# A change to a kernel

A Trainium2 kernel in Tile. Each change is traced through the code before it is run; then its result is given, and at the end why.

## The inputs

From the reference program:

~~~python
D_MODEL = 2048
BATCH = 1
SEQ = 512
DEPTH = 1
CHUNK = 64
LEFT_CHUNKS = 8
BAND = LEFT_CHUNKS + 1
N_HEADS = 16
HEAD_DIM = 64
ATTN_WIDTH = N_HEADS * HEAD_DIM
MAX_REL = 128
POOL_WINDOWS = (2, 4, 8, 16)
N_POOL_GROUPS = len(POOL_WINDOWS)
POOL_WIDTH = D_MODEL // 2
POOL_GROUP = POOL_WIDTH // N_POOL_GROUPS
IN_WIDTH = 3 * ATTN_WIDTH + POOL_WIDTH + 2 * D_MODEL
D_FF = ((8 * D_MODEL + 3 * 256 - 1) // (3 * 256)) * 256
EPS = 1e-6
NEG_INF = -1e30
kernel_name = "hybrid_chunk_attn_pool_gated_block"
_drawn_inputs = setup_inputs
def setup_inputs(seed: int = 0) -> dict:
    key = jax.random.key(seed)
    ks = jax.random.split(key, 16)
    f32 = jnp.float32
    def nrm(k, shape, fan_in):
        return jax.random.normal(k, shape, f32) * (fan_in ** -0.5)
    def gain(k, shape):
        return 1.0 + 0.02 * jax.random.normal(k, shape, f32)
    return {
        "x": jax.random.normal(ks[0], (BATCH, SEQ, D_MODEL), f32),
        "norm_mix": gain(ks[1], (DEPTH, D_MODEL)),
        "w_in": nrm(ks[2], (DEPTH, D_MODEL, IN_WIDTH), D_MODEL),
        "rel_bias": 0.1 * jax.random.normal(ks[3], (DEPTH, N_HEADS, 2 * MAX_REL + 1), f32),
        "pool_w": nrm(ks[4], (DEPTH, N_POOL_GROUPS, POOL_GROUP, POOL_GROUP), POOL_GROUP),
        "pool_scale": gain(ks[5], (DEPTH, POOL_WIDTH)),
        "w_branch_a": nrm(ks[6], (DEPTH, ATTN_WIDTH, D_MODEL), ATTN_WIDTH),
        "w_branch_b": nrm(ks[7], (DEPTH, POOL_WIDTH, D_MODEL), POOL_WIDTH),
        "w_out": nrm(ks[8], (DEPTH, D_MODEL, D_MODEL), D_MODEL),
        "norm_ffn": gain(ks[9], (DEPTH, D_MODEL)),
        "w_gate_up": nrm(ks[10], (DEPTH, D_MODEL, 2 * D_FF), D_MODEL),
        "w_down": nrm(ks[11], (DEPTH, D_FF, D_MODEL), D_FF),
        "norm_final": gain(ks[12], (D_MODEL,)),
    }
def setup_inputs(seed=0):
    import zlib
    import numpy as np
    out = dict(_drawn_inputs(seed))
    spreads = {}
    factors = {'norm_mix': 5.199,
     'rel_bias': 8.0,
     'pool_scale': 5.705,
     'norm_ffn': 14.193,
     'norm_final': 8.448}
    for name, (base, spread) in spreads.items():
        noise = np.random.default_rng([zlib.crc32(name.encode()), seed]).standard_normal(out[name].shape)
        drawn = base * np.exp(spread * noise) if base else spread * noise
        out[name] = __import__('jax').numpy.asarray(drawn.astype(out[name].dtype))
    for name, factor in factors.items():
        out[name] = (out[name] * factor).astype(out[name].dtype)
    return out
~~~

## The kernel

This version passes the check below. Parts that the changes do not touch are left out, as marked.

~~~python
import math
from collections import deque
from contextlib import ExitStack
import concourse.bass as bass
import concourse.tile as tile
from concourse import mybir
from concourse._compat import with_exitstack
from concourse.masks import make_identity
F32 = mybir.dt.float32
F32R = mybir.dt.float32r
AF = mybir.ActivationFunctionType
ALU = mybir.AluOpType
# ... lines 13 to 16 left out
MAX_REL = 128
WINDOWS = (2, 4, 8, 16)
N_SLOTS = 31
N_SLOTS_B = 16
KU = 4
CU = 256
AHEAD = 3
# ... lines 24 to 37 stand in the diff
    tc: tile.TileContext,
    x: bass.AP,
    norm_mix: bass.AP,
    w_in: bass.AP,
# ... lines 42 to 52 left out
):
    nc = tc.nc
    _, S, D = x.shape
    NT = S // P
    KD = D // P
    H = rel_bias.shape[1]
    AW = w_branch_a.shape[1]
    DH = AW // H
    KA = AW // P
    PWID = w_branch_b.shape[1]
    KB = PWID // P
    F = w_down.shape[1]
# ... lines 65 to 80 left out
    xhl = xtiles.enter_context(tc.tile_pool(name="xhl", bufs=2 * KD, side="right"))
# ... lines 82 to 85 left out
    def slot(dt=F32, name="t", pool=None):
        serial[0] += 1
        if pool is not None:
            return pool.tile([P, 512], dt, tag="b", name=f"{name}_{serial[0]}")
        return slots.tile([P, 512], dt, tag="t", name=f"{name}_{serial[0]}")
    def bank(kind):
        serial[0] += 1
        return psum.tile([P, 512], F32, tag=kind, name=f"ps{kind}_{serial[0]}", bufs=3 if kind == "d" else 5)
    mm = nc.tensor.matmul
# ... lines 95 to 109 left out
    def load_to(n):
        while state["load"] < min(n, len(units)):
# ... lines 112 to 116 left out
    def hi_to(n):
        while state["hi"] < min(n, len(units)):
# ... lines 119 to 122 left out
            nc.scalar.activation(hi_t[i][:, :m], raw_t[i][:, :m], AF.Copy)
            state["hi"] += 1
    def lo_to(n):
        while state["lo"] < min(n, len(units)):
# ... lines 127 to 130 left out
            nc.vector.tensor_tensor(lo_t[i][:, :m], raw_t[i][:, :m], hi_t[i].bitcast(F32)[:, :m], op=ALU.subtract)
            del raw_t[i]
            state["lo"] += 1
    def next_unit():
        i = state["use"]
        state["use"] += 1
        ready = i + (SPLIT if i >= len(FIRST_CUTS) else 2)
        hi_to(ready)
        if i < len(FIRST_CUTS):
            lo_to(ready)
# ... lines 141 to 145 left out
    active, waiting, later = [], deque(), []
    since = [99]
    spacing = [6]
    def step():
        now, later[:] = list(later), []
        for fn in now:
            fn()
        since[0] += 1
        if waiting and since[0] >= spacing[0]:
            active.append(waiting.popleft())
            since[0] = 0
        for g in list(active):
            if next(g, "end") == "end":
                active.remove(g)
        for n in behind:
            lo_to(n)
            load_to(n + AHEAD)
        behind.clear()
    def drain():
        while active or waiting or later:
            step()
    def product(ps, wh, wl, ah, al, start, stop):
        mm(ps, wl, ah, start=start, stop=False)
        mm(ps, wh, ah, start=False, stop=False)
        mm(ps, wh, al, start=False, stop=stop)
    def panel(nk, ah, al, evac, before=None, kind="d"):
        banks = [bank(kind), bank(kind)]
        k0, half = 0, 0
# ... lines 174 to 187 left out
    def split(src, name, scale=None, pool=None):
# ... lines 189 to 204 left out
    for i in range(NB):
        for part in range(3):
            add_panel(w_in, KD, part * AW + i * CU, cuts=FIRST_CUTS if i == part == 0 else None)
    u_order = list(reversed(range(PWID // CU)))
    for i in u_order:
        add_panel(w_in, KD, 3 * AW + i * CU)
# ... lines 211 to 215 left out
    grow = const1.tile([KD, P], F32, name="grow")
    grow2 = const1.tile([KD + KB, P], F32, name="grow2")
# ... lines 218 to 224 left out
    warm = slot(mybir.dt.bfloat16, "warm")
    slots.tile([P, PAD_SLOTS], F32, tag="pad3", name="pad3", bufs=1)
    nc.vector.memset(warm, 0.0)
    ones = slot(F32, "ones")[:, :P]
    nc.vector.memset(ones, 1.0)
    nc.scalar.activation(ones, ones, AF.Copy)
    BW = 640
    rb_sb = slot(F32, "rb")[:H]
    nc.gpsimd.dma_start(rb_sb[:, 0:2 * MAX_REL + 1], rel_bias[0])
    nc.gpsimd.dma_start(grow2[0:KD], norm_ffn.rearrange("o (k p) -> (o k) p", p=P))
    nc.gpsimd.dma_start(grow2[KD:], pool_scale.rearrange("o (k p) -> (o k) p", p=P))
    w_ps = bank("d")
    for _ in range(WARM):
        mm(w_ps, warm[:, :P], warm, start=True, stop=True)
    gains = const.tile([P, 2 * KD + KB], F32, name="gains")
    g_ps = bank("a")
    nc.tensor.transpose(g_ps[:, :KD], grow, ident[:KD, :KD])
    nc.vector.tensor_copy(gains[:, :KD], g_ps[:, :KD])
    xt_dram = [tc.dram_tile([P, 512], F32, name=f"xt{k}_dram") for k in range(KD)]
    XH, XL = [None] * KD, [None] * KD
    def turn_x(k):
        c = max(c for c, (f0, n) in enumerate(x_cols) if f0 <= k * P)
        j = k * P - x_cols[c][0]
        ps = bank("a")
# ... lines 249 to 251 left out
        xt = slot(F32, "xt")
        g = gains[:, k:k + 1]
        nc.scalar.activation(XH[k], ps, AF.Copy, scale=g)
        nc.scalar.activation(xt, ps, AF.Copy, scale=g)
        nc.vector.tensor_tensor(XL[k], xt, XH[k].bitcast(F32), op=ALU.subtract)
        nc.gpsimd.dma_start(xt_dram[k], xt)
# ... lines 258 to 262 left out
    def squares(c):
        for t in range(NT):
            nc.vector.tensor_tensor_reduce(out=junk[:, :x_cols[c][1]], in0=xn[c][:, t], in1=xn[c][:, t], scale=1.0,
                                           scalar=0.0, op0=ALU.mult, op1=ALU.add, accum_out=ssq[:, t, c:c + 1])
            if t % 2:
                yield
    def row_rstd(ss, y, a, tmp):
        nc.vector.tensor_reduce(a, ss, axis=AX.X, op=ALU.add)
        nc.vector.tensor_scalar(a, a, 1.0 / D, EPS, op0=ALU.mult, op1=ALU.add)
        nc.scalar.activation(y, a, AF.Sqrt)
        nc.vector.reciprocal(y, y)
        newton(y, a, tmp)
    def first_norm(then):
        yield
        yield
        for c in range(len(x_cols)):
            yield from squares(c)
        row_rstd(ssq, rstd, small[:, 0], small[:, 1])
        yield
        ps = bank("a")
# ... lines 283 to 285 left out
        ps = bank("a")
        nc.tensor.transpose(ps[:, :KD + KB], grow2, ident[:KD + KB, :KD + KB])
        nc.vector.tensor_copy(gains[:, KD:], ps[:, :KD + KB])
        yield
        yield from then()
    rb_dram = tc.dram_tile([H, BW], F32, name="rb_dram")
    last = 2 * MAX_REL
    nc.gpsimd.tensor_copy(rb_sb[:, last + 1:], rb_sb[:, last:last + 1].to_broadcast([H, 512 - last - 1]))
    nc.gpsimd.dma_start(rb_dram[:, :512], rb_sb)
    nc.gpsimd.dma_start(rb_dram[:, 512:], rb_sb[:, 512 - (BW - 512):])
    Q, K, KL, VS, YA = {}, {}, {}, {}, {}
    y_dram = {(b, j): tc.dram_tile([P, 512], F32, name=f"y{b}{j}_dram") for b in "ab" for j in range(KB)}
    LOHALF, HIHALF = slice(0, DH), slice(DH, 2 * DH)
    def evac_q(pair, ps):
        tmp = slot(F32, "qf")
        nc.vector.scalar_tensor_tensor(tmp, ps, 1.0 / math.sqrt(DH), r_bc, op0=ALU.mult, op1=ALU.mult)
        qa, qb = slot(F32R, "qa"), slot(F32R, "qb")
        nc.scalar.activation(qa[LOHALF], tmp[LOHALF], AF.Copy)
        nc.scalar.activation(qb[HIHALF], tmp[HIHALF], AF.Copy)
        def rest():
            nc.vector.tensor_tensor(qa[HIHALF], tmp[LOHALF], qa.bitcast(F32)[LOHALF], op=ALU.subtract)
            nc.vector.tensor_tensor(qb[LOHALF], tmp[HIHALF], qb.bitcast(F32)[HIHALF], op=ALU.subtract)
        later.append(rest)
        Q[2 * pair], Q[2 * pair + 1] = qa, qb
# ... lines 310 to 326 stand in the diff
        while k0 < KD:
            hi, lo, n = next_unit()
            for b in range(2):
                for k in range(n):
                    kk = k0 + k
                    for t in (2 * b, 2 * b + 1):
                        o = banks[b][:, (t % 2) * CU:(t % 2 + 1) * CU]
                        tok = slice(t * P, (t + 1) * P)
                        first = kk == 0 and t % 2 == 0
                        final = kk == KD - 1
                        mm(o, XH[kk][:, tok], hi[:, k], start=first, stop=False, skip_group_check=True)
                        mm(o, XH[kk][:, tok], lo[:, k], start=False, stop=False, skip_group_check=True)
                        mm(o, XL[kk][:, tok], hi[:, k], start=False, stop=final, skip_group_check=True)
                step()
                if k0 + n == KD:
# ... lines 342 to 344 left out
    def evac_v(i, t, ps, pool):
        vs = slot(F32R, "vs", pool)
# ... lines 347 to 349 left out
        nc.scalar.activation(v4[:, :, 0], p3, AF.Copy, scale=r)
        later.append(lambda: nc.vector.scalar_tensor_tensor(
            v4[:, :, 1], p3, r, v4.bitcast(F32)[:, :, 0], op0=ALU.mult, op1=ALU.subtract))
        VS[i, t] = vs
    S_AT = {3: (0, 0), 2: (1, 0), 0: (1, 384), 1: (2, 0)}
    T_AT = {0: (0, 0), 1: (1, 0), 3: (1, 384), 2: (2, 0)}
    T_LEN = (512, 512, 256)
    def attention(h):
# ... lines 358 to 364 stand in the diff
        nc.gpsimd.memset(bias[0:64, 0:64], NEG_INF)
        stat = slots.tile([P, 4, NT], F32, tag="stat", name=f"stat{h}", bufs=3)
        mx, neg, den, inv = (stat[:, n] for n in range(4))
        ps = {}
        def scores(t):
            b, c = S_AT[t]
            if c == 0:
                ps[b] = bank("a")
            n = (t + 1) * P
# ... lines 374 to 380 stand in the diff
            if c == 0:
                sc[b] = slot(F32, "sc")
            n = (t + 1) * P
            nc.vector.tensor_tensor_reduce(out=sc[b][:, c:c + n], in0=ps[b][:, c:c + n],
                                           in1=bias[:, 0:n][:, ::-1], scale=1.0, scalar=-3.0e38,
                                           op0=ALU.add, op1=ALU.max, accum_out=mx[:, t:t + 1])
# ... lines 387 to 419 left out
        def parts_h(b):
            n = T_LEN[b]
            ph[b] = slot(F32R, "ph")
            nc.scalar.activation(ph[b][:, :n], tp[b][:, :n], AF.Copy)
        def parts_l(b):
            n = T_LEN[b]
            pl[b] = slot(F32R, "pl")
            nc.vector.tensor_tensor(pl[b][:, :n], tp[b][:, :n], ph[b].bitcast(F32)[:, :n], op=ALU.subtract)
# ... lines 428 to 445 left out
        for kt in (0, 1, 2, 3):
            b, c = T_AT[kt]
            n = 512 - kt * P
            for part in (ph, pl):
                mm(o_ps[:, kt * P:], VS[i, kt][:, hh * 2 * DH:(hh + 1) * 2 * DH], part[b][:, c:c + n],
# ... lines 451 to 453 left out
        low = slot(F32, "ol")
        nc.scalar.activation(low[LOHALF], o_ps[HIHALF], AF.Copy)
        yield
        if not odd:
            YA[pair] = slot(F32, "ya")
        nc.vector.tensor_tensor(YA[pair][hi_half], o_ps[LOHALF], low[LOHALF], op=ALU.add)
        if odd:
            nc.gpsimd.dma_start(y_dram["a", pair], YA[pair])
    X_TURNS = {0: (2,), 1: (3,), 2: (4, 5), 3: (6, 7), 4: (8, 9), 5: (10, 11), 6: (12, 13), 7: (14, 15)}
    def turn_ahead(half):
        for k in X_TURNS.get(half, ()):
# ... lines 465 to 476 left out
    active.append(norm_gen)
    for i in range(NB):
        if i == 0:
            panel(KD, XH, XL, lambda oc, ps: q0.append(ps), turn_ahead, "a")
            panel(KD, XH, XL, lambda oc, ps: evac_k(oc, ps))
            for _ in norm_gen:
# ... lines 483 to 485 left out
        else:
            panel(KD, XH, XL, lambda oc, ps, i=i: evac_q(2 * i + oc, ps))
            panel(KD, XH, XL, lambda oc, ps, i=i: evac_k(2 * i + oc, ps))
# ... lines 489 to 492 left out
    def evac_u(m, ps):
        U[m] = slot(F32, "u", mid)
# ... lines 495 to 499 left out
    def pooling(g):
        w = WINDOWS[g]
        pw = slot(F32, "pw")
# ... lines 503 to 506 left out
        for j in range(2):
            u = U.pop(2 * g + j)
            prev, sh = u, 1
            while sh < w:
                s = slot(F32, "s")
                nc.vector.tensor_tensor(s[:, sh:], prev[:, sh:], prev[:, :512 - sh], op=ALU.add)
# ... lines 513 to 515 left out
            d = slot(F32, "d")
            nc.vector.scalar_tensor_tensor(d[:, w:], prev[:, w:], 1.0 / w, u[:, w:], op0=ALU.mult, op1=ALU.subtract)
            nc.vector.tensor_tensor(d[:, :w], prev[:, :w], inv_cnt[:, g, :w], op=ALU.mult)
            nc.vector.tensor_tensor(d[:, :w], d[:, :w], u[:, :w], op=ALU.subtract)
# ... lines 520 to 524 left out
        for e in range(2):
# ... lines 526 to 531 left out
            yb = slot(F32, "yb")
            nc.scalar.activation(yb, ps, AF.Copy, scale=gains[:, 2 * KD + m:2 * KD + m + 1])
            nc.gpsimd.dma_start(y_dram["b", m], yb)
            yield
    late = ctx.enter_context(ExitStack())
    pools = {}
    righted = ctx.enter_context(ExitStack())
# ... lines 539 to 544 stand in the diff
    live = [0]
    def new_half():
        while live[0] >= 2:
            yield
        live[0] += 1
        serial[0] += 1
        return pools["half"].tile([P, 2, 2, 512], F32, tag="h", name=f"half_{serial[0]}", bufs=2)
    building = [False]
    def build(forms, h, half):
        while building[0]:
            yield
# ... lines 556 to 561 stand in the diff
        a11, a12 = half[:, :, 0, 0:256], half[:, :, 1, 0:256]
        a21, a22 = half[:, :, 0, 256:512], half[:, :, 1, 256:512]
        serial[0] += 1
        s = pools["half"].tile([P, 2, 256], F32, tag="s", name=f"s_{serial[0]}", bufs=1)
        s3 = pools["half"].tile([P, 2, 256], F32, tag="s3", name=f"s3_{serial[0]}", bufs=1)
        tt = nc.vector.tensor_tensor
        plan = [("P1", a11, 1), ("P5", s, 1), ("P7", s3, 1), ("P6", s, -1), ("P2", a12, 1), ("P3", s, 1), ("P4", a22, 1)]
        def low(p, src, sign):
            hi, lo = forms[p][:, prs, 0].bitcast(F32), forms[p][:, prs, 1]
            if sign > 0:
                tt(lo, src, hi, op=ALU.subtract)
            else:
                nc.vector.scalar_tensor_tensor(lo, src, -1.0, hi, op0=ALU.mult, op1=ALU.subtract)
        tt(s, a22, a21, op=ALU.subtract)
        tt(s3, a11, a21, op=ALU.subtract)
        for n, (p, src, sign) in enumerate(plan):
            nc.scalar.activation(forms[p][:, prs, 0], src, AF.Copy, scale=float(sign))
            if n:
                low(*plan[n - 1])
            if n == 2:
                tt(s, s, a11, op=ALU.add)
            elif n == 4:
                tt(s, s, a12, op=ALU.subtract)
            yield
        low(*plan[-1])
    def build_from(forms, tiles):
        hs = []
        for h in range(2):
            half = yield from new_half()
            for j in range(4):
                nc.sync.dma_start(half[:, j // 2, j % 2], tiles[4 * h + j])
            hs.append(half)
            yield
        for h in range(2):
            yield from build(forms, h, hs[h])
# ... lines 597 to 599 left out
    def bank2(kind):
        serial[0] += 1
        if kind == "a":
            return ps2.tile([P, 512], F32, tag="a", name=f"psa_{serial[0]}", bufs=2)
        return ps2.tile([P, 2, 512], F32, tag=kind, name=f"ps{kind}_{serial[0]}", bufs=2 if kind == "x" else 1)
    jobs, wunits = [], []
    class Job:
        def __init__(self, w, k0, npair, c1, c2, forms, done, acc=None, preload=None):
            self.w, self.k0, self.npair, self.c, self.forms = w, k0, npair, (c1, c2), forms
            self.done, self.acc, self.preload = done, acc, preload
            self.base = len(wunits)
            self.nh = npair // 2
            jobs.append(self)
            for p in PRODUCTS:
                for h in range(self.nh):
                    wunits.append((self, p, h))
            self.raw = {}
        def quarter(self, s, f, h):
            r0 = (self.k0 + 4 * h) * P
            v = self.w[r0:r0 + 4 * P, self.c[f]:self.c[f] + 512]
            return v.rearrange("(k s p) c -> s p k c", s=2, p=P)[s]
        def at(self, p, h):
            return self.base + PRODUCTS.index(p) * self.nh + h
    loads = []
# ... lines 624 to 640 stand in the diff
        j.raw[q, h] = t
        return t
    def wide(t):
        return t.rearrange("p (k c) -> p k c", c=512)
    def load2_to(n):
# ... lines 646 to 675 stand in the diff
        while st2["hi"] < min(n, len(wunits)):
            i = st2["hi"]
            t_to(i + 1)
            hi_t[-1 - i] = staged("hi", f"w{i}")
            nc.scalar.activation(hi_t[-1 - i], source(i), AF.Copy)
            st2["hi"] += 1
    def lo2_to(n):
        while st2["lo"] < min(n, len(wunits)):
            i = st2["lo"]
            hi2_to(i + 1)
            lo_t[-1 - i] = staged("lo", f"w{i}")
            nc.vector.tensor_tensor(lo_t[-1 - i], source(i), hi_t[-1 - i].bitcast(F32), op=ALU.subtract)
            st2["lo"] += 1
    TOK = (slice(0, P), slice(P, 2 * P))
    def evacuate(j, p, ps, o):
        add, sub = ALU.add, ALU.subtract
        if p in ("P1", "P5", "P6"):
# ... lines 693 to 699 stand in the diff
        if p != "P4":
            nc.vector.tensor_tensor(o[blk], o[blk], ps, op=add if p == "P2" else sub)
        elif not j.acc:
            o[blk] = ctile()
            nc.scalar.activation(o[blk], ps, AF.Copy)
        elif j is jobs[-1]:
            for t in range(2):
# ... lines 707 to 714 stand in the diff
        j.done(blk, o[blk])
    def run_job(j):
# ... lines 717 to 725 stand in the diff
                t_to(i + SPLIT + 1)
                hi2_to(i + SPLIT)
                lo2_to(i + SPLIT)
                hi, lo = wide(hi_t.pop(-1 - i)), wide(lo_t.pop(-1 - i))
                for t in range(2):
                    for k in range(2):
                        fh, fl = forms[p][:, 2 * h + k, 0, TOK[t]], forms[p][:, 2 * h + k, 1, TOK[t]]
                        first = p in ("P1", "P5", "P2") and h == 0 and k == 0
                        last = h == j.nh - 1 and k == 1
                        mm(ps[:, t], fh, lo[:, k], start=first, stop=False, skip_group_check=True)
                        mm(ps[:, t], fh, hi[:, k], start=False, stop=False, skip_group_check=True)
                        mm(ps[:, t], fl, hi[:, k], start=False, stop=last, skip_group_check=True)
# ... lines 738 to 744 stand in the diff
    BLK = ("11", "12", "21", "22")
    x1p = {(p, b): tc.dram_tile([P, 2, 512], F32, name=f"x1p{p}{b}") for p in range(2) for b in BLK}
    x1d = {(p, b): tc.dram_tile([P, 2, 512], F32, name=f"x1d{p}{b}") for p in range(2) for b in BLK}
# ... lines 748 to 751 left out
    def turned(src, th, half):
        for c2 in range(2):
            ps = bank2("a")
# ... lines 755 to 759 left out
            o = half[:, c2, :, th * 256:(th + 1) * 256]
            nc.scalar.activation(o, ps.rearrange("p (s n) -> p s n", s=2), AF.Copy)
    def x1_squares(p, b, c):
        th, fb = int(b[0]) - 1, int(b[1]) - 1
        nc.gpsimd.dma_start(x1d[p, b], c)
        yield
        for t in range(2):
            nc.scalar.activation(sq, c[:, t], AF.Square,
                                 accum_out=ssq1[:, 2 * th + t, 2 * p + fb:2 * p + fb + 1])
            yield
    def turned_all(forms, fb, cs, m0=None):
        half = yield from new_half()
        for n in range(4):
            ps = bank2("a")
            for tt in range(NT):
                nc.tensor.transpose(ps[:, tt * P:(tt + 1) * P], cs[tt // 2][:, tt % 2, n * P:(n + 1) * P], ident)
# ... lines 776 to 786 stand in the diff
        yield from g
    def in_turn(*gs):
        for g in gs:
            yield from g
    def o_done(kb, p):
        ready = {}
        def done(b, c):
            if kb == 0:
# ... lines 795 to 805 stand in the diff
    sg = {(f, p, th): tc.dram_tile([P, 2, 512], F32, name=f"sg{f}_{p}_{th}")
# ... lines 807 to 813 stand in the diff
            for t in range(2):
                nc.scalar.activation(c[:, t], c[:, t], AF.Sigmoid, scale=rstd[:, 2 * th + t:2 * th + t + 1])
                yield
            nc.gpsimd.dma_start(sg[f, p, th], c)
        def done(b, c):
# ... lines 819 to 825 stand in the diff
        nc.sync.dma_start(s, sg[which, 2 * p + int(b[1]) - 1, int(b[0]) - 1])
        yield
        yield
        nc.vector.tensor_tensor(c, c, s, op=ALU.mult)
    def b_done(p):
        def store_t(b, c):
            yield from gated(0, p, b, c)
            nc.gpsimd.dma_start(td[p, b], c)
        def done(b, c):
            active.append(store_t(b, c))
        return done
    def a_done(p):
        ready = {}
        def merge(b, c):
# ... lines 840 to 851 stand in the diff
    def second_norm():
        row_rstd(ssq1, r2, fin[:, 0], fin[:, 1])
        yield
    NG = F // 512
    gp = {(p, b): tc.dram_tile([P, 2, 512], F32, name=f"gp{p}_{b}") for p in range(NG) for b in BLK}
    hid = {}
    def hidden(p, th, gate, up):
        for t in range(2):
            nc.scalar.activation(gate[:, t], gate[:, t], AF.Silu, scale=r2[:, 2 * th + t:2 * th + t + 1])
        yield
        for t in range(2):
            nc.vector.scalar_tensor_tensor(up[:, t], up[:, t], r2[:, 2 * th + t:2 * th + t + 1], gate[:, t],
                                           op0=ALU.mult, op1=ALU.mult)
            yield
        yield
        if p not in hid:
            hid[p] = yield from new_half()
        yield from turned(up, th, hid[p])
        if th == 1:
            yield from build_down(p)
    def g_done(kb, p):
        got = {}
        def done(b, c):
            if kb == 0:
# ... lines 876 to 897 stand in the diff
    def d_done(b, p):
        def done(blk, c):
            if b < n_down - 1:
                nc.gpsimd.dma_start(x1d[p, blk], c, accum_op=ALU.add)
            else:
                last_done(p, blk, c)
        return done
    ys = {}
    FINAL = (1, "21")
    def last_done(p, blk, c):
        th, fb = int(blk[0]) - 1, int(blk[1]) - 1
        ys[p, blk] = y = c
        f0 = p * 1024 + fb * 512
        def rest():
            for t in range(2):
                col = ssq2[:, 2 * th + t, 2 * p + fb:2 * p + fb + 1]
# ... lines 914 to 920 stand in the diff
            rows(1)
# ... lines 922 to 933 stand in the diff
    def rows(th):
        k = slice(2 * th, 2 * th + 2)
        row_rstd(ssq2[:, k], fin[:, 0, k], r3[:, 0, k], r3[:, 1, k])
    def store(th, engines):
        for t in range(2):
            for n in range(4):
                p, fb = n // 2, n % 2
                y = ys[p, BLK[2 * th + fb]][:, t]
                o = out[(2 * th + t) * P:(2 * th + t + 1) * P, n * 512:(n + 1) * 512]
                rr = fin[:, 0, 2 * th + t:2 * th + t + 1]
                last = (p, BLK[2 * th + fb]) == FINAL
                e = "v" if last or n == 3 or (n and not th) else "s"
                if e not in engines:
                    continue
                if last:
                    nc.vector.scalar_tensor_tensor(y, y, rr, gf[:, n * 512:(n + 1) * 512], op0=ALU.mult, op1=ALU.mult)
                elif e == "v":
                    nc.vector.tensor_scalar(y, y, rr, None, op0=ALU.mult)
                else:
                    nc.scalar.activation(y, y, AF.Copy, scale=rr)
                (nc.sync if e == "v" else nc.scalar).dma_start(o, y)
    order = [("z", kb, p) for kb in range(2) for p in range(4)]
    order += [("b", 0, 0), ("b", 0, 1), ("a", 0, 0), ("a", 0, 1)]
    order += [("o", kb, p) for kb in range(2) for p in range(2)] + [("g", 0, p) for p in range(NG)]
    for p in range(NG):
        order.append(("g", 1, p))
        if p % 2 and p < NG - 2:
            order += [("d", p // 2, 0), ("d", p // 2, 1)]
    order += [("d", b, p) for b in (n_down - 2, n_down - 1) for p in range(2)]
    for what, b, p in order:
        if what == "z":
            acc = {k: zp[p, k] for k in BLK} if b else None
            Job(w_in, 8 * b, NPAIR, GB + p * 512, GA + p * 512, None, z_done(b, p), acc)
        elif what in "ab":
            w = w_branch_a if what == "a" else w_branch_b
            Job(w, 0, NPAIR, p * 1024, p * 1024 + 512, None, (a_done if what == "a" else b_done)(p))
        elif what == "o":
            acc = {k: tok2(x, int(k[0]) - 1, p * 1024 + (int(k[1]) - 1) * 512) for k in BLK}
            if b == 1:
                acc = {k: x1p[p, k] for k in BLK}
            Job(w_out, 8 * b, NPAIR, p * 1024, p * 1024 + 512, None, o_done(b, p), acc)
        elif what == "g":
            acc = {k: gp[p, k] for k in BLK} if b else None
            Job(w_gate_up, 8 * b, NPAIR, p * 512, F + p * 512, None, g_done(b, p), acc)
        else:
            npair = NPAIR if b else NPAIR // 2
            acc = {k: x1d[p, k] for k in BLK} if b == n_down - 1 else None
            Job(w_down, 8 * b - 4 if b else 0, npair, p * 1024, p * 1024 + 512, None, d_done(b, p), acc)
    plan_loads()
    for n, i in enumerate(u_order):
        if n == len(u_order) - 1:
            load2_to(1)
            lo2_to(1)
        panel(KD, XH, XL, lambda oc, ps, i=i: evac_u(2 * i + oc, ps))
        active.append(pooling(i))
    lo2_to(2)
    XH = XL = None
# ... lines 991 to 998 stand in the diff
    early.close()
    early_ps.close()
    forms_pool("B", "left")
    rawp = late.enter_context(tc.tile_pool(name="raw2", bufs=N_RAW2, reuse_waits="tile"))
    cpools = [late.enter_context(tc.tile_pool(name="c", bufs=N_C, reuse_waits="tile"))]
# ... lines 1004 to 1014 stand in the diff
        j = jobs[n]
# ... lines 1016 to 1035 stand in the diff
                    step()
                righted.close()
                ypool = late.enter_context(tc.tile_pool(name="y", bufs=8, reuse_waits="tile", side="right"))
# ... lines 1039 to 1048 stand in the diff
        "w_out", "norm_ffn", "w_gate_up", "w_down", "norm_final"]
_OUT = (1, 512, 2048)
def kernel(**inputs):
    import numpy as np
    import concourse.bacc as bacc
    from concourse.bass_utils import run_bass_kernel_spmd
# ... lines 1055 to 1065 left out
~~~

## The check

Each version is built for the chip and then run in the instruction-level simulator with its race detector on. The run must end, and the outputs must be finite and agree with the reference within bounds. A version can fail by a data race, a semaphore race, a deadlock, NaN or inf, wrong values, a read of memory that it has not written, or a refusal by the build. The simulator fills memory that was never written with NaN and refuses most reads of bytes that still belong to an earlier tile. Tile gives a tile its slot at its first write; tiles of one tag take their slots in the order in which the code first writes them, while other ready work may be reordered; a deadlock over slots is found when the kernel is built.

## Change 1, to the kernel above

~~~diff
--- before.py
+++ after.py
@@ -24,14 +24,15 @@
 SPLIT = 3
 FIRST_CUTS = (2, 2, 4, 4, 4)
 WARM = 7
-PRODUCTS = ("P1", "P5", "P6", "P3", "P7", "P2", "P4")
+PRODUCTS = ("P1", "P5", "P6", "P2", "P7", "P3", "P4")
 NP = len(PRODUCTS)
 NPAIR = 4
 N_RAW2 = 6
 N_C = 6
 LOAD_AHEAD = 7
+A_WAIT = 2
 PAD_CONST, PAD_CONST1, PAD_SLOTS, PAD_RIGHT = 88, 64, 80, 120
-T_BY_DMA = False
+T_BY_DMA = ("P4",)
 @with_exitstack
 def hybrid_block_kernel(
     ctx: ExitStack,
@@ -310,17 +311,18 @@
     def evac_k(pair, ps):
         tmp = slot(F32, "kf")
         nc.vector.tensor_tensor(tmp, ps, r_bc, op=ALU.mult)
-        ka, kb, kl = slot(F32R, "ka"), slot(F32R, "kb"), slot(F32R, "kl")
+        ka, kb, la, lb = (slot(F32R, n) for n in ("ka", "kb", "la", "lb"))
         nc.scalar.activation(ka[LOHALF], tmp[LOHALF], AF.Copy)
         nc.scalar.activation(kb[HIHALF], tmp[HIHALF], AF.Copy)
         nc.scalar.activation(ka[HIHALF], tmp[LOHALF], AF.Copy)
         nc.scalar.activation(kb[LOHALF], tmp[HIHALF], AF.Copy)
         def rest():
-            nc.vector.tensor_tensor(kl[LOHALF], tmp[LOHALF], ka.bitcast(F32)[LOHALF], op=ALU.subtract)
-            nc.vector.tensor_tensor(kl[HIHALF], tmp[HIHALF], kb.bitcast(F32)[HIHALF], op=ALU.subtract)
+            for half in (LOHALF, HIHALF):
+                nc.vector.tensor_tensor(la[half], tmp[LOHALF], ka.bitcast(F32)[LOHALF], op=ALU.subtract)
+                nc.vector.tensor_tensor(lb[half], tmp[HIHALF], kb.bitcast(F32)[HIHALF], op=ALU.subtract)
         later.append(rest)
         K[2 * pair], K[2 * pair + 1] = ka, kb
-        KL[pair] = kl
+        KL[2 * pair], KL[2 * pair + 1] = la, lb
     def panel_v(i, pool):
         banks = [bank("d"), bank("d")]
         k0 = 0
@@ -358,7 +360,7 @@
         i, pair, odd = h // (CU // DH), h // 2, h % 2
         hh = h % (CU // DH)
         hi_half = HIHALF if odd else LOHALF
-        q, k, kl = Q.pop(h), K.pop(h), KL[pair]
+        q, k, kl = Q.pop(h), K.pop(h), KL.pop(h)
         bias = slot(F32, "bias")
         nc.sync.dma_start(bias, bass.AP(tensor=rb_dram.tensor, offset=rb_dram.offset + h * BW + 1,
                                         ap=[[1, P], [1, 512]]))
@@ -374,7 +376,7 @@
             o = ps[b][:, c:c + n]
             tok = slice(t * P, (t + 1) * P)
             mm(o, q[:, tok], k[:, :n], start=True, stop=False)
-            mm(o, q[hi_half, tok], kl[hi_half, :n], start=False, stop=True)
+            mm(o, q[:, tok], kl[:, :n], start=False, stop=True)
         sc = {}
         def biased(t):
             b, c = S_AT[t]
@@ -539,6 +541,15 @@
     def forms_pool(which, side):
         pools[which] = (righted if side == "right" else late).enter_context(
             tc.tile_pool(name=f"forms{which}", bufs=1, side=side, reuse_waits="tile"))
+    left = {"A": 0, "B": 0}
+    def get_forms(kept, key, which, n):
+        while key not in kept and left[which]:
+            yield
+        if key not in kept:
+            left[which] = n
+            kept[key] = new_forms(which)
+            kept[key].update(pool=which, built=0)
+        return kept[key]
     def new_forms(which):
         serial[0] += 1
         return {p: pools[which].tile([P, NPAIR, 2, 256], F32R, tag=f"f{p}", name=f"f{p}_{serial[0]}") for p in PRODUCTS}
@@ -556,6 +567,7 @@
         building[0] = True
         yield from build_forms(forms, h, half)
         live[0] -= 1
+        forms["built"] += 1
         building[0] = False
     def build_forms(forms, h, half):
         prs = slice(2 * h, 2 * h + 2)
@@ -624,17 +636,13 @@
     def plan_loads():
         for j in jobs:
             for h in range(j.nh):
-                loads.append((j.at("P1", h), j, "11", h))
-                loads.append((j.at("P5", h) - (4 if T_BY_DMA else 0), j, "t1" if T_BY_DMA else "12", h))
-                loads.append((j.at("P6", h), j, "22", h))
-                if T_BY_DMA:
-                    loads.append((j.at("P7", h) - 4, j, "t3", h))
-                loads.append((j.at("P2", h), j, "21", h))
+                for p, q in (("P1", "11"), ("P5", "12"), ("P6", "22"), ("P2", "21")):
+                    loads.append((j.at(p, h), j, q, h))
         loads.sort(key=lambda x: x[0])
     def rawtile(j, q, h):
         serial[0] += 1
         name = f"r{q}_{serial[0]}"
-        if q == ("t1" if T_BY_DMA else "11"):
+        if q == "11":
             t = stage.tile([P, KU * CU], F32, tag="raw", name=name, bufs=AHEAD)
         else:
             t = rawp.tile([P, KU * CU], F32, tag="r", name=name)
@@ -646,30 +654,32 @@
         while loads and loads[0][0] <= n:
             _, j, q, h = loads.pop(0)
             t = rawtile(j, q, h)
-            s, f = {"11": (0, 0), "12": (0, 1), "21": (1, 0), "22": (1, 1), "t1": (0, 0), "t3": (1, 1)}[q]
-            nc.sync.dma_start(wide(t), j.quarter(s, f, h))
-            if q[0] == "t":
-                nc.gpsimd.dma_start(wide(t), j.quarter(0, 1, h), accum_op=ALU.add)
+            nc.sync.dma_start(wide(t), j.quarter(int(q[0]) - 1, int(q[1]) - 1, h))
     st2 = {"t": 0, "hi": 0, "lo": 0}
     def source(i):
         j, p, h = wunits[i]
-        a = ("t1" if T_BY_DMA else "11") if p in ("P5", "P6") else "11"
-        q = {"P1": "11", "P5": a, "P6": a, "P3": "22", "P7": "t3" if T_BY_DMA else "12", "P2": "21", "P4": "21"}[p]
+        q = {"P3": "22", "P7": "12", "P2": "21", "P4": "21"}.get(p, "11")
         return j.raw[q, h]
     def t_to(n):
         while st2["t"] < min(n, len(wunits)):
             i = st2["t"]
             j, p, h = wunits[i]
             r = {q: t for (q, hh), t in j.raw.items() if hh == h}
-            run = r.get("t1", r.get("11"))
+            run = r.get("11")
             lo2_to(i - j.nh + 1)
-            if p == "P5" and not T_BY_DMA:
+            if p == "P5":
                 nc.vector.tensor_tensor(run, run, r["12"], op=ALU.add)
             elif p == "P6":
                 nc.vector.tensor_tensor(run, run, r["22"], op=ALU.add)
-            elif p == "P7" and not T_BY_DMA:
-                nc.vector.tensor_tensor(r["12"], r["12"], r["22"], op=ALU.add)
-            elif p == "P4":
+                if "P7" in T_BY_DMA:
+                    nc.gpsimd.dma_start(r["12"], r["22"], accum_op=ALU.add)
+            elif p == "P7":
+                if "P7" not in T_BY_DMA:
+                    nc.vector.tensor_tensor(r["12"], r["12"], r["22"], op=ALU.add)
+                if "P4" in T_BY_DMA:
+                    lo2_to(j.at("P2", h) + 1)
+                    nc.gpsimd.dma_start(r["21"], run, accum_op=ALU.add)
+            elif p == "P4" and "P4" not in T_BY_DMA:
                 nc.vector.tensor_tensor(r["21"], r["21"], run, op=ALU.add)
             st2["t"] += 1
     def hi2_to(n):
@@ -693,7 +703,7 @@
             blk = {"P1": "11", "P5": "22", "P6": "12"}[p]
             o[blk] = ctile()
             nc.scalar.activation(o[blk], ps, AF.Copy, scale=1.0 if p == "P1" else -1.0)
-            if j.acc and p != "P6":
+            if j.acc:
                 nc.gpsimd.dma_start(o[blk], j.acc[blk], accum_op=add)
             return
         blk = {"P3": "12", "P7": "22", "P2": "11", "P4": "21"}[p]
@@ -707,8 +717,6 @@
                 nc.vector.tensor_tensor(o[blk][:, t], o[blk][:, t], ps[:, t], op=add)
         else:
             nc.vector.tensor_tensor(o[blk], o[blk], ps, op=add)
-        if j.acc and p == "P3":
-            nc.gpsimd.dma_start(o[blk], j.acc[blk], accum_op=add)
         if j.acc and p == "P7":
             o["21"] = ctile()
             nc.sync.dma_start(o["21"], j.acc["21"])
@@ -717,9 +725,9 @@
         forms, o = j.forms, {}
         X, Y = bank2("x"), None
         for n, p in enumerate(PRODUCTS):
-            if p in ("P5", "P2"):
+            if p == "P5":
                 Y = bank2("y")
-            ps = Y if p in ("P5", "P3", "P2") else X
+            ps = Y if p in ("P5", "P3") else bank2("x") if p == "P2" else X
             for h in range(j.nh):
                 i = j.base + n * j.nh + h
                 load2_to(i + LOAD_AHEAD)
@@ -738,7 +746,7 @@
                 step()
                 if h == j.nh - 1:
                     later.append(lambda p=p, ps=ps: evacuate(j, p, ps, o))
-                    if j is jobs[-1] and p in ("P2", "P4"):
+                    if j is jobs[-1] and p in ("P3", "P4"):
                         step()
     def tok2(ap, th, c0):
         return ap[th * 256:(th + 1) * 256, c0:c0 + 512].rearrange("(t p) c -> p t c", p=P)
@@ -776,11 +784,8 @@
             yield
             g = 1.0 if m0 is None else gains[:, m0 + n:m0 + n + 1]
             nc.scalar.activation(half[:, n // 2, n % 2], ps, AF.Copy, scale=g)
-        yield from build(forms() , fb, half)
-    def gu_of(p):
-        if p not in gu_forms:
-            gu_forms[p] = new_forms("AB"[p])
-        return gu_forms[p]
+        f = yield from forms
+        yield from build(f, fb, half)
     def wait_then(n, g):
         for _ in range(n):
             yield
@@ -795,11 +800,11 @@
                 nc.gpsimd.dma_start(x1p[p, b], c)
                 return
             ready[b] = c
-            active.append(wait_then(3 if b == "12" else 1, x1_squares(p, b, c)))
-            if b[0] == "2":
+            active.append(wait_then(1, x1_squares(p, b, c)))
+            if "1" + b[1] in ready and "2" + b[1] in ready:
                 fb = int(b[1]) - 1
-                cs = ready["1" + b[1]], c
-                active.append(wait_then(2, turned_all(lambda: gu_of(p), fb, cs, KD + p * 8 + fb * 4)))
+                cs = ready["1" + b[1]], ready["2" + b[1]]
+                active.append(wait_then(2, turned_all(get_forms(gu_forms, p, "AB"[p], NG), fb, cs, KD + p * 8 + fb * 4)))
         return done
     gu_forms = {}
     zp = {(p, b): tc.dram_tile([P, 2, 512], F32, name=f"zp{p}_{b}") for p in range(4) for b in BLK}
@@ -807,7 +812,6 @@
           for f in range(2) for p in range(4) for th in range(2)}
     td = {(p, b): tc.dram_tile([P, 2, 512], F32, name=f"t{p}_{b}") for p in range(2) for b in BLK}
     m_forms = {}
-    branch_run = [0]
     def z_done(kb, p):
         def gate(b, c):
             th, f = int(b[0]) - 1, int(b[1]) - 1
@@ -819,7 +823,7 @@
             if kb == 0:
                 nc.gpsimd.dma_start(zp[p, b], c)
             else:
-                active.append(wait_then(2 if b == "12" else 0, gate(b, c)))
+                active.append(gate(b, c))
         return done
     def gated(which, p, b, c):
         s = ctile()
@@ -840,12 +844,11 @@
             yield from gated(1, p, b, c)
             nc.gpsimd.dma_start(c, td[p, b], accum_op=ALU.add)
             ready[b] = c
-            if b[0] == "2":
+            if "1" + b[1] in ready and "2" + b[1] in ready:
                 fb = int(b[1]) - 1
-                yield
-                yield
-                yield from turned_all(lambda: m_forms[p] if p in m_forms else m_forms.setdefault(p, new_forms("AB"[p])),
-                                      fb, (ready["1" + b[1]], c))
+                for _ in range(A_WAIT):
+                    yield
+                yield from turned_all(get_forms(m_forms, p, "AB"[p], 2), fb, (ready["1" + b[1]], ready["2" + b[1]]))
         def done(b, c):
             active.append(merge(b, c))
         return done
@@ -876,22 +879,17 @@
                 nc.gpsimd.dma_start(gp[p, b], c)
                 return
             got[b] = c
-            if b == "11":
+            if b == "12":
                 active.append(hidden(p, 0, got["11"], got["12"]))
             elif b == "21":
                 active.append(hidden(p, 1, got["21"], got["22"]))
         return done
     d_forms = {}
-    down_run = [0]
-    gates_run = [0]
     def build_down(p):
         b, h = (p + 1) // 2, (p + 1) % 2 if p else 0
         last = b == n_down - 1
-        while gates_run[0] < NG if last else down_run[0] < 2 * b:
-            yield
-        if b not in d_forms:
-            d_forms[b] = new_forms("B" if last else "A")
-        yield from build(d_forms[b], h, hid.pop(p))
+        f = yield from get_forms(d_forms, b, "B" if last else "A", 2)
+        yield from build(f, h, hid.pop(p))
     n_down = (NG + 1) // 2
     ssq2 = const.tile([P, NT, 4], F32, name="ssq2")
     r3 = const.tile([P, 2, NT], F32, name="r3")
@@ -914,7 +912,7 @@
                 nc.scalar.activation(sq, y[:, t], AF.Square, accum_out=col)
                 if (p, blk) != FINAL:
                     nc.vector.tensor_tensor(y[:, t], y[:, t], gf[:, f0:f0 + 512], op=ALU.mult)
-                if p == 0 or fb:
+                if p == 0 or blk == "22":
                     yield
         def end():
             store(0, "v")
@@ -922,12 +920,12 @@
             store(0, "s")
             store(1, "vs")
             yield
-        if (p, blk) == (1, "11"):
+        if (p, blk) == (1, "12"):
             active.append(in_turn(rest(), rows_then(0)))
         elif (p, blk) == FINAL:
             active.append(in_turn(rest(), end()))
         else:
-            active.append(wait_then(3 if blk == "12" else 0, rest()))
+            active.append(rest())
     def rows_then(th):
         rows(th)
         yield
@@ -991,8 +989,11 @@
     xtiles.close()
     forms_pool("A", "right")
     pools["half"] = righted.enter_context(tc.tile_pool(name="half", bufs=2, side="right", reuse_waits="tile"))
-    z_forms = {0: new_forms("A")}
-    active.append(build_from(z_forms[0], xt_dram[:8]))
+    z_forms = {}
+    def build_z0():
+        f = yield from get_forms(z_forms, 0, "A", 4)
+        yield from build_from(f, xt_dram[:8])
+    active.append(build_z0())
     spacing[0] = 0
     drain()
     midpool.close()
@@ -1004,11 +1005,11 @@
     ps2 = late.enter_context(tc.tile_pool(name="psum2", bufs=1, space=bass.MemoryType.PSUM, reuse_waits="tile"))
     y_forms = {}
     def build_y(which):
-        y_forms[which] = new_forms("B" if which == "a" else "A")
-        yield from build_from(y_forms[which], [y_dram[which, j] for j in range(KA)])
+        f = yield from get_forms(y_forms, which, "B" if which == "a" else "A", 2)
+        yield from build_from(f, [y_dram[which, j] for j in range(KA)])
     def build_z1():
-        z_forms[1] = new_forms("B")
-        yield from build_from(z_forms[1], xt_dram[8:])
+        f = yield from get_forms(z_forms, 1, "B", 4)
+        yield from build_from(f, xt_dram[8:])
     load2_to(LOAD_AHEAD - 2)
     lo2_to(SPLIT - 1)
     for n, (what, b, p) in enumerate(order):
@@ -1016,20 +1017,20 @@
         if what == "z":
             if p == 0:
                 active.append(build_y("b") if b else build_z1())
-            j.forms = z_forms[b]
+            kept, key = z_forms, b
         elif what in "ab":
             if (what, p) == ("b", 0):
                 active.append(build_y("a"))
-            j.forms = y_forms[what]
+            kept, key = y_forms, what
         elif what == "o":
-            j.forms = m_forms[b]
+            kept, key = m_forms, b
         elif what == "g":
             if (b, p) == (0, 0):
                 active.append(wait_then(14, second_norm()))
             if b == 0:
-                j.forms = gu_forms[0]
+                kept, key = gu_forms, 0
             else:
-                j.forms = gu_forms[1]
+                kept, key = gu_forms, 1
         else:
             if b == n_down - 1 and p == 0:
                 while active:
@@ -1039,10 +1040,12 @@
                 gf = ypool.tile([P, D], F32, name="gf", bufs=1)
                 nc.gpsimd.dma_start(gf, bass.AP(tensor=norm_final.tensor, offset=norm_final.offset, ap=[[0, P], [1, D]]))
                 cpools.append(ypool)
-            j.forms = d_forms[b]
+            kept, key = d_forms, b
+        while key not in kept or kept[key]["built"] < j.nh:
+            step()
+        j.forms = kept[key]
         run_job(j)
-        down_run[0] += what == "d"
-        gates_run[0] += (what, b) == ("g", 1)
+        left[j.forms["pool"]] -= 1
     while active or later:
         step()
 _INS = ["x", "norm_mix", "w_in", "rel_bias", "pool_w", "pool_scale", "w_branch_a", "w_branch_b",
~~~

### Trace

1. Hunks in order.
- Constants: `PRODUCTS` becomes P1, P5, P6, P2, P7, P3, P4; `A_WAIT` is new; `T_BY_DMA = ("P4",)`.
- `evac_k`: two full tiles `la`, `lb` per pair replace one `kl` (tag "t", 31 slots). `KL` is keyed by head and popped.
- `scores`: the second matmul covers 128 rows.
- `get_forms`, `left`, `built`: Python gating of the forms pools A and B.
- Loads, `source`, `t_to`: P4's operand sum becomes an accumulating DMA.
- `evacuate`: block 12's `acc` is added at P6.
- `run_job`: P2 takes a second "x" PSUM tile.
- Done callbacks, triggers and yields follow the new block order. The main loop waits on `built` and decrements `left`.

2. Attention operands. For an even head, `qa` holds q-high in partitions 0–63 and q-low in 64–127; `ka` holds k-high in both halves. `la[half] = tmp[LOHALF] - ka[LOHALF]` is written for both halves, so `mm(o, q[:, tok], kl[:, :n])` adds qh·kl + ql·kl. The extra low·low term makes the score more exact. For an odd head, `lb` comes from HIHALF, matching `qb`. Both inputs of each subtract start at the same partition (0 or 64), so the VectorE hazard with inputs in different quadrants does not arise. `rest` is in `later`, run by the next `step()`; the v panel lies between it and the heads. All 128 rows are written.

3. Do the extra slots jam tag "t"? Per block of two pairs, K tiles go from 6 to 8; with one block being consumed while the next is produced, at most 4 more are live. Each head pops `Q`, `K` and `KL` once, and `kl` is read only in `scores`, at the head's start. Parts of `attention` and the lines that queue heads are left out, so the peak against 31 cannot be totalled. The printed lines show no cycle; this stays a residual risk.

4. PSUM. "x" is two tiles of two banks, "y" one of two, "a" two of one: 4+2+2 = 8. In a job X serves P1, P6, P7, P4; Y serves P5, P3; P2 has its own x tile. `first = p in ("P1", "P5", "P2")` starts each of the three. Each `ps[:, t]` is one bank, so P2's start clears no bits of X or Y, and P3 still adds onto M5 in Y. Slots: Xj, P2j, then Xj+1 takes the tile freed by P2j's evacuation, and P2j+1 the tile freed by P4j's. Y is written next only after P3's evacuation. Each wait points to earlier work.

5. Block algebra. 11 = M1, then +M2. 22 = -M5, then minus (M1+M6+M7). 12 = -(M1+M6), then minus (M5+M3). 21 = M1+M6+M7+M4. X at P7 contains M1+M6+M7 because P2 no longer intervenes in it, and Y at P3 is M5+M3. `if j.acc:` at P6 adds acc["12"] after the ACT copy and before P3's subtract; removing the P3 add keeps it to one addition. Blocks finish 11, 22, 12, 21.

6. Weights, nh = 2: indices P1 0,1; P5 2,3; P6 4,5; P2 6,7; P7 8,9; P3 10,11; P4 12,13. `run` goes 11, 11+12, 11+12+22. At P7, 12 becomes 12+22, and 21 += `run` by DMA. Is 21 overwritten before P2 is split? `lo2_to(j.at("P2", h) + 1)` at index 8 is `lo2_to(7)`, which emits P2 h0's subtract first; index 9 gives `lo2_to(8)`. The recursion into `t_to(7)` does nothing, since `st2["t"]` is 8. For nh = 1, it is `lo2_to(i)` with P2 at i-1. P7 h0 is reached at unit 5, whose `load2_to(12)` has already loaded 21. P4 then reads 21, ordered behind the DMA by Tile. The DMA is fp32 to fp32 on GpSimd, which the Trainium skill's DMA page requires for accumulation.

7. Raw slots. Next job's 12 h0 (index 16) loads at unit 9; P7 h0's lo was emitted at unit 6. Its 22 h0 (18) loads at unit 11; P3 h0's lo came at unit 8. Its 21 h0 (20) loads at 13; P4 h0's at 10. Stage tag "raw" has three: index 15 loads at unit 8, and `run` h0 was last read at unit 5. In the nh = 1 jobs, indices 14 and 15 join only the second job's 11: three. The first early call, `load2_to(1)`, touches only "11" tiles, before `rawp` exists.

8. Can `get_forms` spin? A: z0 takes 4, four z jobs spend them; y-b takes 2, two b jobs; m0 takes 2, o(0,0) and o(0,1); gu0 takes NG = 11 after that, spent by g(0,*); then d0 to d4 take 2 each. B: z1 4, y-a 2, m1 2, gu1 11, d5 2. Each request waits for jobs whose own forms are already built or queued. d5 waits for g(1,10).

9. Halves (two live). hid[1] waits for d0's two jobs; these need only hid[0], `built` 1 = nh. hid[1] and hid[2] both go to d1 before g3 finishes. At the end hid[7], hid[8] build after d3, then hid[9] holds one until g(1,10) is counted. d4 needs only 7 and 8. `while active: step()` then empties before `righted.close()`, and d5 lives in B, not in the closed side.

10. Callers. `hidden` fires at "12" with 11 present, and at "21" with 22 present. `turned_all` fires when both of a column are in `ready`: 12/22 first, 11/21 last. Two generators with one key: the first sets `kept`, the second returns it. `second_norm` waits 14 steps; the last `x1_squares` needs about four.

11. Tag "c", six slots, in a(0,0): steps, two per product. 11 (2), 22 (4), 12 (6), s11 (9), s22 (11), s12 and 21 and s21 by 15. The next job's 11 and 22 reuse s12 and s21, multiplied at 15 and 17. Its 12 (step 20) needs 22 or 12 of job 0, whose transposes are emitted at 17 to 20. The last one follows that write in code, but needs only an "a" bank and an already taken half, and its transposes are on PE while the write is on ACT, so they can pass it: no circle.

12. Final rows. (1,"12") triggers `rows(0)`; 11's `rest` for p = 1 has no yield and ran earlier. 22's `rest` yields twice, over by step 13; FINAL runs after P4 and its `rows(1)` reads written sums. `ypool` has eight slots for its eight final blocks; block 21 of d(4,1), evacuated after `ypool` opens, takes one first and frees it after its DMA.

13. Weighing. The riskiest new access is the accumulating DMA into `r["21"]`, closed by `lo2_to(j.at("P2", h) + 1)`. What stays open is slot pressure in tag "t", which would appear as a build deadlock. No printed line leads to a failure, so the forecast is a pass.

Verdict before the run: it passes the check (chance of passing: 77 in 100).

### Result

The version passed the check. It also gave the right result on a Trainium2 chip.

## Why change 1 passed

A near version read memory that it had not written, or went out of bounds:

~~~text
RuntimeError: Attempt to read data for sbuf tensor fP2_750_7965 (id: 1168) accessed memory that's potentially conflicting with
  - fP2_608_5716 (line 546, id: 826)
~~~

From that version to this one (the hunks that bear on the fault; 17 others are left out):

~~~diff
--- before.py
+++ after.py
@@ -25,5 +25,5 @@
 FIRST_CUTS = (2, 2, 4, 4, 4)
 WARM = 7
-PRODUCTS = ("P2", "P1", "P5", "P6", "P3", "P7", "P4")
+PRODUCTS = ("P1", "P5", "P6", "P2", "P7", "P3", "P4")
 NP = len(PRODUCTS)
 NPAIR = 4
@@ -542,4 +542,13 @@
         pools[which] = (righted if side == "right" else late).enter_context(
             tc.tile_pool(name=f"forms{which}", bufs=1, side=side, reuse_waits="tile"))
+    left = {"A": 0, "B": 0}
+    def get_forms(kept, key, which, n):
+        while key not in kept and left[which]:
+            yield
+        if key not in kept:
+            left[which] = n
+            kept[key] = new_forms(which)
+            kept[key].update(pool=which, built=0)
+        return kept[key]
     def new_forms(which):
         serial[0] += 1
@@ -559,4 +568,5 @@
         yield from build_forms(forms, h, half)
         live[0] -= 1
+        forms["built"] += 1
         building[0] = False
     def build_forms(forms, h, half):
@@ -1037,8 +1041,10 @@
                 nc.gpsimd.dma_start(gf, bass.AP(tensor=norm_final.tensor, offset=norm_final.offset, ap=[[0, P], [1, D]]))
                 cpools.append(ypool)
-            j.forms = d_forms[b]
+            kept, key = d_forms, b
+        while key not in kept or kept[key]["built"] < j.nh:
+            step()
+        j.forms = kept[key]
         run_job(j)
-        down_run[0] += what == "d"
-        gates_run[0] += (what, b) == ("g", 1)
+        left[j.forms["pool"]] -= 1
     while active or later:
         step()
~~~

The change could most easily have broken where a job reads forms that are still being built. `build_forms` writes them across several steps, in the order P1, P5, P7, P6, P2, P3, P4, while `run_job` emits matmuls on `forms[p][:, 2 * h + k, ...]`. The passing version holds each job back with `while key not in kept or kept[key]["built"] < j.nh: step()`, and `forms["built"] += 1` follows each finished half. So every write of the forms stands in the code before the job's first read.

The near version assigned `j.forms` straight from the dictionary and began every job with P2, which the builder writes fifth. Its message has the newer tile `fP2_750_7965` read while the bytes are in conflict with the older `fP2_608_5716`: a read ahead of the new tile's write, whole or for one half. Which job did it is not printed; that P2's leading place exposed it is likely. The deciding rule comes from the check and the message: Tile gives a slot at the first write, and most reads of bytes still belonging to an earlier tile are refused, as this one was.

The kernel before change 1 has no such wait either. There P1 led both orders and P2 came sixth, so step timing was likely what protected it.

The trace in hindsight. The forecast was right, but no step followed a form tile from its write to its first matmul; step 8 checked only that the gate cannot spin, and step 13 named another access as riskiest.

Steps 6 and 13 credit `lo2_to(j.at("P2", h) + 1)` with the ordering. For nh = 2 at index 8 the earlier `lo2_to(i - j.nh + 1)` is already `lo2_to(7)`; the credited line repeats it, and unit 4's `lo2_to(i + SPLIT)` had already emitted that subtract.

Step 11, "11 (2), 22 (4), 12 (6)": `step()` precedes `later.append`, so 3, 5 and 7. Its "12 (step 20)" is 21, after transposes 17 to 20 if a half is free, and then "The last one follows that write in code" is false too.

Step 5's "because P2 no longer intervenes in it" is wrong: before the change P2 took a new "y" tile and never wrote X.

Step 3 rested on left-out lines; the result settles that tag "t" does not deadlock.

To carry over. When a change reorders the products that read a set of tiles built over several steps, compare the builder's write order with the new read order and find the line that holds the reader until the build is complete.
